# Transformer block: adaptive norm, gated linear attention, Fourier mixing and feed-forward

A Trainium2 kernel in Tile, and a series of changes to it. Each change is traced through the code, then its result is given.

The kernel works on nine 128-row tiles in three groups: `zmm` projects the normalised input and interleaves the `gla` generators, `dft` does the Fourier mixing, `out_mm` projects and adds the residual, and `ffn` runs the convolutional feed-forward. Each fp32 operand of `mm3` is split into a high and a low `F32R` part, and `mm3` accumulates three products on TensorE into PSUM. ScalarE, VectorE and GpSimd split operands, normalise and apply gates, while DMAs bring in weights and pass intermediates through DRAM tiles. In `ffn`, `up` makes the activation pair for each of 22 row blocks, `down` accumulates it into three `acc` tiles, and `post` normalises and stores the result. The scheduler derives its waits from tile accesses and hands out a pool's slots per tag in the order of first writes.

## The inputs

The reference program's inputs, by name, type and shape:

~~~text
x_prompt: float32 [1, 128, 1024]
x_sample: float32 [1, 1024, 1024]
state_gla: float32 [1, 1, 2, 4, 64, 128]
c: float32 [1, 1024]
c_ctx: float32 [1024]
g_pre_mix: float32 [1, 1024]
g_post_mix: float32 [1, 1024]
g_pre_ffn: float32 [1, 1024]
g_post_ffn: float32 [1, 1024]
w_ada: float32 [1, 1024, 6144]
b_ada: float32 [1, 6144]
w_in: float32 [1, 1024, 2080]
w_gate_f: float32 [1, 16, 256]
b_gate_f: float32 [1, 256]
w_gate_b: float32 [1, 16, 256]
b_gate_b: float32 [1, 256]
g_gla: float32 [1, 128]
w_out: float32 [1, 1024, 1024]
w_up: float32 [1, 1024, 5632]
conv_w: float32 [1, 3, 5632]
conv_b: float32 [1, 5632]
w_down: float32 [1, 2816, 1024]
~~~

## The kernel

This version passes the check below. Parts that the changes do not touch are left out, as marked.

~~~python
import math
from collections import deque
from contextlib import ExitStack
import numpy as np
import concourse.bass as bass
import concourse.mybir as mybir
import concourse.tile as tile
F32 = mybir.dt.float32
F32R = mybir.dt.float32r
BF16 = mybir.dt.bfloat16
I32 = mybir.dt.int32
AF = mybir.ActivationFunctionType
ALU = mybir.AluOpType
PSUM = bass.MemoryType.PSUM
DRAM = bass.MemoryType.DRAM
P = 128
D = 1024
KT = D // P
NT = 9
NG = 3
GT = 3
GN = GT * P
HEADS = 4
DFF = 2816
NK = DFF // P
EPS = 1e-6
IN_COLS = 2080
C_F, C_Q, C_K, C_V, C_A, C_G = 0, 512, 768, 1024, 1536, 1568
NV = C_G - C_V
ROWS_A = 68
WR, WB, HB, DB, UB = 6, 5, 10, 3, 3
ZSHARE, ASHARE = 4, 2
_ = None
ORDER = [3, _, _, 0, _, _, _, _, 0, 0, 1, 1, 0, 1, 2, 2, 0, 0, 2, 1, 1, 1, 2, 2, 2]
ORDER_END = 16
CW_ROWS = 88
YK, GK = 3, 5
XI, LI, FN = 7, 4, 8
LAST = 3
class Background:
    def __init__(self):
        self.queue = deque()
    def add(self, gen):
        self.queue.append(gen)
    def tick(self, n=1):
        while n > 0 and self.queue:
            try:
                next(self.queue[0])
                n -= 1
            except StopIteration:
                self.queue.popleft()
    def drain(self):
        while self.queue:
            self.tick()
def steps(nk, ni, tail=2):
    tail = min(tail, nk)
    for k in range(nk - tail):
        for i in range(ni):
            yield k, i
    for i in range(ni):
        for k in range(nk - tail, nk):
            yield k, i
class K:
    def __init__(self, tc, io, outs):
        self.tc = tc
        self.nc = tc.nc
        self.io = io
        self.outs = outs
        self.st = tc.nc.scalar
        self.nw = 0
        self.bg = Background()
        self.slow = Background()
    def hi(self, out, src, eng="a"):
        nc = self.nc
        if eng == "a":
            nc.scalar.copy(out, src)
        elif eng == "p":
            nc.gpsimd.tensor_scalar(out, src, 1.0, 0.0, op0=ALU.mult, op1=ALU.add)
        else:
            nc.vector.tensor_copy(out, src)
    def lo(self, out, src, hi, eng="v"):
        e = self.nc.vector if eng == "v" else self.nc.gpsimd
        e.tensor_tensor(out=out, in0=src, in1=hi.bitcast(F32), op=ALU.subtract)
    def wsplit(self, wh, wl, w, share):
        self.nw += 1
        self.split(wh, wl, w, el="p" if self.nw % share == 0 else "v")
    def split(self, out_hi, out_lo, src, eh="a", el="v"):
        self.hi(out_hi, src, eh)
        self.lo(out_lo, src, out_hi, el)
    def mm3(self, out, ah, al, bh, bl, first, last):
        mm = self.nc.tensor.matmul
        mm(out, ah, bh, start=first, stop=False)
        mm(out, ah, bl, start=False, stop=False)
        mm(out, al, bh, start=False, stop=last)
    def rstd(self, pool, ss, n, scale):
        nc = self.nc
        r = pool.tile([P, n], F32, tag="rstd", name="rstd", bufs=4)
        nc.vector.tensor_scalar(r, ss, scale, EPS, op0=ALU.mult, op1=ALU.add)
        nc.gpsimd.tensor_tensor(out=r, in0=r, in1=self.neghalf[:, :n], op=ALU.pow)
        return r
    def run(self):
        tc, nc, io = self.tc, self.nc, self.io
        pool = lambda es, name, **kw: es.enter_context(tc.tile_pool(name=name, reuse_waits="tile", **{"bufs": 1, **kw}))
        with ExitStack() as es:
            self.c = c = pool(es, "const")
            self.hx = pool(es, "hx")
            self.dr = pool(es, "dram", space=DRAM)
            dram = lambda n, w: [self.dr.tile([P, w], F32, name=f"{n}{t}") for t in range(NT)]
            self.d_x1 = dram("dx1_", D)
            self.d_gz, self.d_o, self.d_q = (dram(n, 512) for n in ("dgz", "do", "dq"))
            self.d_zf = self.dr.tile([P, NT, 512], F32, name="dzf")
            self.d_g = self.dr.tile([4, D], F32, name="dgates")
            self.constants()
            self.d_y = self.dr.tile([P, HEADS, NT * P], F32, name="dy")
# ... lines 115 to 121 left out
            def swap():
                ega.close()
                self.dc = pool(edc, "dftc")
            self.swap = swap
            with ExitStack() as e1:
# ... lines 127 to 129 left out
                self.gla_setup()
                first = self.ada_first()
                next(first)
                self.slow.add(self.ada_rest())
                self.zmm(0, first)
                for g in range(1, NG):
                    self.zmm(g)
                self.slow.drain()
            self.bg.drain()
            with ExitStack() as e2:
# ... lines 140 to 142 left out
                for t in (8, 7, 6):
                    self.bg.add(self.final(t, self.gb))
                self.dft()
                self.bg.drain()
# ... lines 147 to 157 left out
            for g in (2, 1, 0):
                if g:
                    for t in (3 * g - 1, 3 * g - 2, 3 * g - 3):
                        self.bg.add(self.final(t, self.ob))
                else:
                    self.bg.add(self.norm2(2))
                self.out_mm(g)
            eoa.close()
# ... lines 166 to 170 left out
            self.fr = pool(es, "ffnr", side="right")
            self.fp = pool(es, "ffn", side="right")
            for g in (2, 1, 0):
                self.ffn(g)
    def constants(self):
        nc, c, io = self.nc, self.c, self.io
        self.rc = c.tile([16, P], F32, name="rc")
        self.ra = c.tile([49, P], F32, name="ra")
# ... lines 179 to 182 left out
        self.ident = c.tile([P, P], F32, name="ident")
# ... lines 184 to 187 left out
        self.neghalf = c.tile([P, 4], F32, name="neghalf")
        nc.gpsimd.memset(self.neghalf, -0.5)
        self.cw = c.tile([P, 4, 44], F32, name="cw")
        self.cols = c.tile([P, 49], F32, name="cols")
        self.AB = c.tile([P, 2, 2, 2, KT], F32, name="AB")
    def gla_setup(self):
        nc, io, ga, gb, mid = self.nc, self.io, self.ga, self.gb, self.mid
        self.d0 = ga.tile([P, HEADS, P + 1], F32, name="d0")
        nc.vector.memset(self.d0, 1.0)
        nc.vector.memset(self.d0[:, :, 0:1], 0.0)
        self.maskf = gb.tile([P, P], I32, name="maskf")
        self.dbl = gb.tile([P, P], F32, name="dbl")
        self.qd = [gb.tile([P, HEADS, 2, P], F32R, name=f"q{n}") for n in "hl"]
        for q in self.qd:
            nc.gpsimd.memset(q.bitcast(F32), 0.0)
        self.sgn = ga.tile([P, 2], F32, name="sgn")
        nc.gpsimd.memset(self.sgn[0:64, 0:1], 1.0 / 16)
        nc.gpsimd.memset(self.sgn[0:64, 1:2], -1.0 / 16)
        nc.gpsimd.memset(self.sgn[64:128, 0:1], -1.0 / 16)
        nc.gpsimd.memset(self.sgn[64:128, 1:2], 1.0 / 16)
        self.ones = ga.tile([P, 1], F32, name="ones")
        nc.gpsimd.memset(self.ones, 1.0)
        self.zh = ga.tile([P, GN], F32R, name="zh")
        self.zl = ga.tile([P, GN], F32R, name="zl")
        nc.gpsimd.memset(self.zh.bitcast(F32)[0:64], 0.0)
        nc.gpsimd.memset(self.zh.bitcast(F32)[0:1], 1.0)
        nc.gpsimd.memset(self.zl.bitcast(F32)[0:64], 0.0)
        self.sk = [mid.tile([P, HEADS, P], F32, name=f"sk{t}") for t in range(1, NT)]
        self.sk.insert(0, None)
        self.fac = [mid.tile([P, 3, HEADS], F32, name=f"fac{t}") for t in range(NT)]
        self.wg = ga.tile([P, HEADS, P], F32, tag="E", name="wg")
        nc.gpsimd.memset(self.wg, 0.0)
    def gla_loads(self):
        nc, io, ga, wg = self.nc, self.io, self.ga, self.wg
        for o, s in ((0, "f"), (1, "b")):
            hs = slice(64 * o, 64 * o + 64)
            for base in (64, 96):
                nc.sync.dma_start(wg[base + 16 * o:base + 16 + 16 * o, :, hs],
                                  io["w_gate_" + s].rearrange("o r (h d) -> (o r) h d", d=64))
            nc.sync.dma_start(wg[0:1, :, hs], io["b_gate_" + s].rearrange("o (h d) -> o h d", d=64))
        self.wgh = ga.tile([P, HEADS, P], F32R, name="wgh")
        self.wgl = ga.tile([P, HEADS, P], F32R, name="wgl")
# ... lines 230 to 234 left out
    def wtile(self, n=512, first=False):
        zw = self.zw
        if first:
            tag = ("kt", "kh", "vh", "kl", "ah", "vl", "al", "wr")[self.nw % 8]
            bufs = WR if tag == "wr" else 3 if tag[0] == "v" else 2
            w = (zw if tag == "wr" else self.gb).tile([P, n], F32, tag=tag, name="wr", bufs=bufs)
        else:
            w = zw.tile([P, n], F32, tag="wr", name="wr", bufs=WR)
        wh = zw.tile([P, n + 32 if n > 512 else n], F32R, tag="wh", name="wh", bufs=WB)
        wl = zw.tile([P, 512], F32R, tag="wl", name="wl", bufs=WB)
        return w, wh, wl
    def ada_setup(self):
        nc, c, io, zw = self.nc, self.c, self.io, self.zw
        self.load_pc(zw)
        ps = self.pm.tile([P, 512], F32, tag="m", name="ps_c")
        nc.tensor.transpose(ps[:, :16], self.rc, self.ident[:16, :16])
        sc = zw.tile([P, 2, KT], F32, name="sc")
        nc.scalar.activation(sc, ps[:, :16].rearrange("p (s k) -> p s k", s=2), AF.Silu)
        self.sil = st = zw.tile([P, 4 * KT + P], F32R, name="st")
        nc.gpsimd.memset(st.bitcast(F32), 0.0)
        for s in range(2):
            nc.scalar.copy(st[:, s:4 * KT:4], sc[:, s, :])
        for s in range(2):
            nc.vector.tensor_tensor(out=st[:, 2 + s:4 * KT:4], in0=sc[:, s, :],
                                    in1=st[:, s:4 * KT:4].bitcast(F32), op=ALU.subtract)
        self.sel = zw.tile([4, 2], F32, name="sel")
        nc.scalar.dma_start(self.sel, io["k_sel"])
    def ada_half(self, col, res):
        nc, zw = self.nc, self.zw
        first = col < 2 * D
        early = col % D == 0 and first
        acc = (self.pz if early else self.pm).tile([P, 512], F32, tag="z" if early else "m", name="ada")
        for k in range(KT):
            w, wh, wl = self.wtile(first=first)
            nc.sync.dma_start(w, self.io["w_ada"][0, k * P:(k + 1) * P, col:col + 512])
            self.wsplit(wh, wl, w, 1 << 30 if first else ASHARE)
            nc.tensor.matmul(acc, self.sil[:, 4 * k:4 * k + P], wh, start=k == 0, stop=False)
            nc.tensor.matmul(acc, self.sil[:, 4 * k:4 * k + P], wl, start=False, stop=k == KT - 1)
            if k < KT - 1:
                yield
        r = zw.tile([4, 512], F32, tag="adar", name="adar", bufs=1)
        nc.scalar.copy(r, acc[0:4, :])
        res.append(r)
    def modulate(self, which, base, n, bcol, gcol):
        nc = self.nc
        ks = slice(4 * n, 4 * n + 4)
        for what in (1, 0):
            res = []
            yield from self.ada_half(base + what * D + n * 512, res)
            pp = self.pm.tile([P, 512], F32, tag="m", name="ps_col")
# ... lines 285 to 295 left out
    def gate(self, i, p):
        nc, io, zw = self.nc, self.io, self.zw
        for n in range(2):
# ... lines 299 to 301 left out
            gq, gb = (zw.tile([2, 512], F32, tag=n, name=n, bufs=1) for n in ("gq", "gb"))
            nc.sync.dma_start(gq, io["g_post_ffn" if i else "g_post_mix"][:, o:o + 512].to_broadcast([2, 512]))
            nc.sync.dma_start(gb, io["b_ada"][:, p * D + o:p * D + o + 512].to_broadcast([2, 512]))
            pp = self.pm.tile([P, 512], F32, tag="m", name="ps_g")
# ... lines 306 to 310 left out
    def ada_first(self):
        nc = self.nc
        for n in range(2):
            for i, _ in enumerate(self.modulate(0, 0, n, 0, 32)):
# ... lines 315 to 317 left out
                if n == 0 and i == LI:
                    for dst, src in self.late:
                        nc.sync.dma_start(dst, src)
                    ps = self.pm.tile([P, 512], F32, tag="m", name="ps_c")
# ... lines 322 to 328 left out
    def ada_rest(self):
        nc, io = self.nc, self.io
        cwr = io["conv_w"].rearrange("o j (k p) -> (o j k) p", p=P)
        cr = [self.zw.tile([CW_ROWS, P], F32, tag="stg", name=f"cr{i}", bufs=2) for i in range(2)]
# ... lines 333 to 335 left out
        for i in range(2):
            ps = self.pm.tile([P, 512], F32, tag="m", name="ps_cw")
# ... lines 338 to 344 left out
    def load_gates(self, i, pool):
        nc = self.nc
        self.G = []
        for s in range(2):
            g = pool.tile([P, D], F32, name=f"G{s}")
            nc.sync.dma_start(g, self.d_g[2 * i + s:2 * i + s + 1, :].to_broadcast([P, D]))
            self.G.append(g)
    def normalise(self, x):
        nc = self.nc
        junk = self.hx.tile([P, D], BF16, tag="junk", name="junk", bufs=1)
        ss = self.hx.tile([P, 1], F32, tag="ss", name="ss", bufs=4)
        nc.scalar.activation(junk, x, AF.Square, accum_out=ss)
        return self.rstd(self.hx, ss, 1, 1.0 / D)
    def to_h(self, xs, g, which, pool, tag, k, hp):
        nc = self.nc
        pp = pool.tile([P, 512], F32, tag=tag, name="ps_x")
# ... lines 361 to 363 left out
        hk = hp.tile([P, GN], F32R, tag="hh", name="hh", bufs=nb)
        lk = hp.tile([P, GN], F32R, tag="hl", name="hl", bufs=nb)
        raw = self.hx.tile([P, GN], F32, tag="hraw", name="hraw", bufs=2)
        A = self.AB[:, which, 0]
        B = self.AB[:, which, 1]
# ... lines 369 to 373 left out
    def load_pc(self, pool):
        self.pc = pool.tile([P, 512], F32, name="pc")
        self.nc.sync.dma_start(self.pc, self.io["k_pc"])
    def xtile(self, t, pool, x):
# ... lines 378 to 383 left out
        if t < 3 and pool is self.zw:
            pr = self.gb.tile([P, 512], F32, tag=("at", "kv")[i], name="pr", bufs=1)
        else:
            pr = pool.tile([P, 512], F32, tag="pr", name="pr", bufs=1)
# ... lines 388 to 392 left out
    def xload(self, g):
        nc = self.nc
        self.xs = xs = []
        for t in range(3 * g, 3 * g + 3):
            x = self.hx.tile([P, D], F32, tag="x", name="x", bufs=3)
            self.xtile(t, self.zw, x)
            r = self.normalise(x)
            nc.vector.tensor_scalar(x, x, r, None, op0=ALU.mult)
            xs.append(x)
    def xprep(self, g):
        self.hnext = []
        for k in range(KT):
            self.hnext.append(self.to_h(self.xs, g, 0, self.pm, "m", k, self.hx))
            yield
    def zmm(self, g, first=None):
# ... lines 408 to 426 left out
        def tick(new):
            if new:
                self.bg.tick()
                self.slow.tick()
        acc = [self.pz.tile([P, 512], F32, tag="z", name="zv") for _ in range(4)]
        get = weights(C_V, NV)
        v = [None] * 3
        for k, i in steps(KT, 4):
# ... lines 435 to 456 left out
            else:
                vh = gb.tile([P, 512], F32R, tag="vh", name="vh", bufs=3)
                vl = gb.tile([P, 512], F32R, tag="vl", name="vl", bufs=3)
# ... lines 460 to 464 left out
        def run(order):
            for i in order:
                if callable(i):
                    i()
                elif i is not None:
                    next(gl[i])
                yield
# ... lines 472 to 476 left out
        acc = [self.pz.tile([P, GN], F32, tag="z", name="zqk") for _ in range(4)]
        get = weights(C_Q, 512)
        for k, i in steps(KT, 4):
# ... lines 480 to 483 left out
            if k == KT - 1:
                if i == 0:
                    qk += [ga.tile([P, HEADS, GN], F32, tag=f"qk{j}", name=f"qk{j}") for j in range(2)]
# ... lines 487 to 497 left out
        for name, col in (("f", C_F), ("g", C_G)):
# ... lines 499 to 501 left out
            acc = [self.pz.tile([P, 512], F32, tag="z", name="zt") for _ in range(3)]
            get = weights(col, 512)
            for k, i in steps(KT, 3):
# ... lines 505 to 513 left out
                if name == "g":
                    st = zw.tile([P, 512], F32, tag="stg", name="stg", bufs=2)
                    nc.scalar.activation(st, acc[i], AF.Silu)
                    self.st.dma_start(self.d_gz[t], st)
                else:
                    st = zw.tile([P, 512], F32, tag="stg", name="stf", bufs=2)
                    nc.scalar.copy(st, acc[i])
                    self.st.dma_start(self.d_zf[:, t, :], st)
    def decays(self):
        nc = self.nc
        self.u = u = self.ga.tile([P, 3, HEADS, P + 1], F32, tag="u", name="u")
# ... lines 525 to 527 left out
        y = self.ga.tile([P, 3, HEADS, P], F32, tag="qk1", name="y")
        for h in range(HEADS):
            py = self.pm.tile([P, GN], F32, tag="m", name="ps_y")
# ... lines 531 to 537 left out
    def gla(self, t, dec, qk, v):
# ... lines 539 to 542 left out
        def tmp(tag, dt=F32, bufs=2):
            gp = self.ga if tag in ("E", "ep") else self.gb
            return gp.tile(H3, dt, tag=tag, name=tag, bufs=bufs)
        def bc(col, rows=slice(0, P)):
            n = rows.stop - rows.start
            return col[rows, :, None].to_broadcast([n, HEADS, P])
        fl = lambda a: a.rearrange("p h d -> p (h d)")
        cs = self.ga.tile([P, HEADS, P + 1], F32, tag="cs", name="cs", bufs=1)
# ... lines 551 to 554 left out
        E = tmp("E", bufs=1)
# ... lines 556 to 581 left out
        for h in range(0, HEADS, 2):
            ps = self.pm.tile([P, 2, 2, P], F32, tag="m", name="ps_a")
# ... lines 584 to 592 left out
        po = self.pm.tile(H3, F32, tag="m", name="ps_o")
# ... lines 594 to 598 left out
        else:
            x = self.hx.tile([P, D], F32, tag="x", name="ox", bufs=3).rearrange("p (j h d) -> p j h d", j=2, h=HEADS)
# ... lines 601 to 604 left out
        pk = self.pm.tile(H3, F32, tag="m", name="ps_k")
# ... lines 606 to 610 left out
        pv = self.pm.tile(H3, F32, tag="m", name="ps_v")
# ... lines 612 to 625 left out
    def states(self, t, s):
        nc = self.nc
        b = slice(64, 128)
        bc = lambda col, r: col[r, :, None].to_broadcast([r.stop - r.start, HEADS, P])
        sk, fac = self.sk, self.fac[t]
        if t > 1:
            nc.gpsimd.tensor_tensor(out=s[b], in0=sk[t][b], in1=bc(fac[:, 2, :], b), op=ALU.mult)
            nc.gpsimd.tensor_tensor(out=sk[t - 1][b], in0=s[b], in1=sk[t - 1][b], op=ALU.add)
        nc.gpsimd.tensor_tensor(out=s, in0=sk[t], in1=bc(fac[:, 0, :], slice(0, P)), op=ALU.mult)
    def dft_constants(self):
        nc, io, dc = self.nc, self.io, self.dc
        def const(src, shape, name):
            raw = self.zw.tile(shape, F32, tag="wr", name=name + "r", bufs=WR)
            nc.sync.dma_start(raw, src)
            h = dc.tile(shape, F32R, name=name + "h")
            l = dc.tile(shape, F32R, name=name + "l")
            self.split(h, l, raw)
            return h, l
# ... lines 644 to 652 left out
    def dft(self):
        nc, io, dp = self.nc, self.io, self.dp
        H3 = [P, HEADS, P]
        def psum(shape):
            return self.pd.tile(shape, F32, tag="d", name="ps_d")
        csp, cd, ce, co = self.csp, self.cd, self.ce, self.co
        def tmp(tag, dt=F32R, bufs=2):
            return dp.tile(H3, dt, tag=tag, name=tag, bufs=bufs)
        def load(h):
            z = dp.tile([P, 8, P], F32, tag="zs", name="zs", bufs=2)
            nc.sync.dma_start(z, self.d_zf[:, 1:, h * P:(h + 1) * P])
            return z
# ... lines 665 to 678 left out
        qs = dp.tile([P, HEADS, 64], F32, tag="qs", name="qsp", bufs=2)
        nc.scalar.copy(qs, pq)
        yp = dp.tile(H3, F32, tag="ys", name="yp", bufs=2)
        nc.vector.tensor_copy(yp[:, :, 0:65:64], pp[:, :, 0:65:64])
        nc.vector.tensor_tensor(out=yp[:, :, 1:64], in0=pp[:, :, 1:64], in1=qs[:, :, 1:64], op=ALU.subtract)
        nc.vector.tensor_tensor(out=yp[:, :, 127:64:-1], in0=pp[:, :, 1:64], in1=qs[:, :, 1:64], op=ALU.add)
        self.st.dma_start(self.d_y[:, :, 0:P], yp)
        pend = None
        def second(h, odd, ah, al, y):
            half = slice(256, 512)
            ps = psum([P, 512])
            self.mm3(ps[:, :256], cd[0][:, 0, :], cd[1][:, 0, :], ah[:, :256], al[:, :256], True, True)
            self.mm3(ps[:, half], cd[0][:, 1, :], cd[1][:, 1, :], ah[:, half], al[:, half], True, True)
            pp = ps[:, :256]
            if not odd:
                ny = psum([P, 2])
                self.mm3(ny, cd[0][:, 0, :], cd[1][:, 0, :], ah[:, 256:258], al[:, 256:258], True, True)
            qs = dp.tile([P, 256], F32, tag="qs", name="qs", bufs=2)
            nc.scalar.copy(qs, ps[:, half])
            if odd:
                nc.vector.tensor_tensor(out=y[:, 1:512:2], in0=pp[:, 0:256], in1=qs, op=ALU.subtract)
                nc.vector.tensor_tensor(out=y[:, 1023:512:-2], in0=pp[:, 0:256], in1=qs, op=ALU.add)
                self.st.dma_start(self.d_y[:, h, P:], y)
            else:
                nc.vector.tensor_copy(y[:, 0:1], pp[:, 0:1])
                nc.vector.tensor_copy(y[:, 512:513], ny[:, 0:1])
                nc.vector.tensor_tensor(out=y[:, 2:512:2], in0=pp[:, 1:256], in1=qs[:, 1:256], op=ALU.subtract)
                nc.vector.tensor_tensor(out=y[:, 1022:512:-2], in0=pp[:, 1:256], in1=qs[:, 1:256], op=ALU.add)
        for h in range(HEADS):
            z = zs[h]
            if h in (1, 2):
                zs.append(load(h + 1))
            y = dp.tile([P, 1024], F32, tag="ys", name="ys", bufs=2)
            for odd in range(2):
                m = co if odd else ce
                e = tmp("e", F32)
                (nc.vector if odd else nc.gpsimd).tensor_tensor(out=e, in0=z[:, 0:4, :], in1=z[:, 4:8, :],
                                        op=ALU.subtract if odd else ALU.add)
                if not odd:
                    f = tmp("ee", F32, 1)
                    for p, op in enumerate((ALU.add, ALU.subtract)):
                        nc.vector.tensor_tensor(out=f[:, 2 * p:2 * p + 2], in0=e[:, 0:2], in1=e[:, 2:4], op=op)
                    e = f
# ... lines 722 to 724 left out
                ah = dp.tile([P, 512], F32R, tag="abh", name="abh", bufs=2)
                al = dp.tile([P, 512], F32R, tag="abl", name="abl", bufs=2)
                if odd:
                    for t in range(4):
                        self.mm3(pa, eh[:, t, :], el[:, t, :], *m[t], t == 0, t == 3)
                    self.split(ah, al, pa)
                else:
                    for p in range(2):
                        for t in range(2):
                            self.mm3(pa[:, p * 256:p * 256 + 256], eh[:, 2 * p + t, :], el[:, 2 * p + t, :],
                                     *(a[:, t * 256:t * 256 + 256] for a in m[p]), t == 0, t == 1)
                    pick = lambda a: a.rearrange("p (c two) -> p two c", two=2)
                    self.split(pick(ah), pick(al), pa.rearrange("p (two c) -> p two c", two=2))
                if pend is not None:
                    second(*pend)
                if h > 0:
                    self.bg.tick(2)
                pend = (h, odd, ah, al, y)
        second(*pend)
    def final(self, t, op):
# ... lines 745 to 747 left out
        names = {} if op is not self.gb else dict(
            gz="kh", fo="kl", fq="at", sh="ah", sl="al", fqh="kth", fql="ktl", sq="kv", st="st")
        def tmp(tag, dt=F32, bufs=2):
            tag = names.get(tag, tag)
            if names:
                bufs = 1 if tag in ("at", "kth", "ktl", "kv", "st") else 2
            return op.tile(H3, dt, tag=tag, name=tag, bufs=bufs)
        i = t % 3
        if i == 2:
            self.mxn = [[self.hx.tile([P, GN], F32R, tag=n, name=n, bufs=HB) for _ in range(HEADS)]
# ... lines 758 to 762 left out
        if t > 0:
            st = tmp("st", bufs=1)
            self.states(t, st)
            q = tmp("fq")
            nc.sync.dma_start(fl(q), self.d_q[t])
            sh, sl, qh, ql = (tmp(n, F32R, 1) for n in ("sh", "sl", "fqh", "fql"))
            self.split(sh, sl, st)
            self.split(qh, ql, q)
            yield
            ps = self.pu.tile(H3, F32, tag=self.utag, name="ps_i")
            for h in range(HEADS):
                self.mm3(ps[:, h, :], qh[:, h, :], ql[:, h, :], sh[:, h, :], sl[:, h, :], True, True)
            nc.vector.tensor_tensor(out=o, in0=ps, in1=o, op=ALU.add)
        sq = tmp("sq", BF16, 1)
        ss = self.hx.tile([P, HEADS], F32, tag="ss4", name="ss4", bufs=3)
        for h in range(HEADS):
            nc.scalar.activation(sq[:, h, :], o[:, h, :], AF.Square, accum_out=ss[:, h:h + 1])
        r = self.rstd(self.hx, ss, HEADS, 1.0 / P)
        for h in range(HEADS):
            nc.vector.scalar_tensor_tensor(gz[:, h, :], o[:, h, :], r[:, h:h + 1], gz[:, h, :],
                                           op0=ALU.mult, op1=ALU.mult)
        yield
        pt = self.pu.tile(H3, F32, tag=self.utag, name="ps_t")
        for h in range(HEADS):
            nc.tensor.transpose(pt[:, h, :], gz[:, h, :], self.ident)
        s = slice(i * P, (i + 1) * P)
        for h in range(HEADS):
            gain = self.cols[:, 48:49]
            nc.scalar.activation(mx[0][h][:, s], pt[:, h, :], AF.Copy, scale=gain)
            nc.vector.scalar_tensor_tensor(mx[1][h][:, s], pt[:, h, :], gain, mx[0][h][:, s].bitcast(F32),
                                           op0=ALU.mult, op1=ALU.subtract)
        yield
    def wide(self, src, cache, k):
        nc, wd = self.nc, self.wd
        new = k not in cache
        if new:
            w = wd.tile([P, D], F32, tag="dr", name="dr", bufs=2)
            nc.sync.dma_start(w, src[k * P:(k + 1) * P, :])
            wh = wd.tile([P, D], F32R, tag="dh", name="dh", bufs=DB)
            wl = wd.tile([P, D], F32R, tag="dl", name="dl", bufs=DB)
            self.split(wh, wl, w)
            cache[k] = (wh, wl)
        return cache[k], new
    def out_mm(self, g):
        nc, io, op = self.nc, self.io, self.oa
        mx = self.mxn
        acc = [self.pa.tile([P, 2, 512], F32, tag="acc", name="acc") for _ in range(3)]
        yh, yl = (op.tile([P, HEADS, GN], F32R, tag=f"y{j}", name=f"y{j}", bufs=1) for j in range(2))
        order = [4, 5, 6, 7, 0, 1, 2, 3]
        for k, i in steps(KT, 3):
            kk = order[k]
            if kk not in self.wout:
                w = self.wo.tile([P, D], F32, tag="or", name="or", bufs=2)
                nc.sync.dma_start(w, io["w_out"][0, kk * P:(kk + 1) * P, :])
                self.wout[kk] = [self.wo.tile([P, D], F32R, name=f"o{n}{kk}") for n in "hl"]
                self.split(*self.wout[kk], w)
            wh, wl = self.wout[kk]
            if k == YK and i == 0:
                for h in range(HEADS):
                    yr = op.tile([P, GN], F32, tag="yr", name="yr", bufs=2)
                    nc.sync.dma_start(yr, self.d_y[:, h, g * GN:(g + 1) * GN])
                    self.split(yh[:, h, :], yl[:, h, :], yr)
            if k == GK and i == 0 and g == NG - 1:
                self.load_gates(0, op)
                self.load_pc(op)
            s = slice(i * P, (i + 1) * P)
            if kk < 4:
                ah, al = yh[:, kk, s], yl[:, kk, s]
            else:
                ah, al = mx[0][kk - 4][:, s], mx[1][kk - 4][:, s]
            for n in range(2):
                ns = slice(n * 512, n * 512 + 512)
                self.mm3(acc[i][:, n, :], ah, al, wh[:, ns], wl[:, ns], k == 0, k == KT - 1)
            if i == 0:
                self.bg.tick(2)
            if k == KT - 1:
                t = 3 * g + i
                hx = g == 2 or g == 1 and i == 0
                x = (self.hx if hx else op).tile([P, D], F32, tag="x", name="xr", bufs=3 if hx else 2)
                self.xtile(t, op, x)
                self.post(op, acc[i], x, self.G[0 if t == 0 else 1], self.d_x1[t])
        self.bg.drain()
    def post(self, pool, acc, x, G, dst, add="p", st=None):
        st = st or self.st
        nc = self.nc
        fa = acc.rearrange("p n c -> p (n c)")
        r = self.normalise(fa)
        y = pool.tile([P, D], F32, tag="yo", name="yo", bufs=1)
        nc.vector.scalar_tensor_tensor(y, fa, r, G, op0=ALU.mult, op1=ALU.mult)
        (nc.gpsimd if add == "p" else nc.vector).tensor_tensor(out=x, in0=y, in1=x, op=ALU.add)
        st.dma_start(dst, x)
    def norm2(self, g):
        nc = self.nc
        xs = []
        for t in range(3 * g, 3 * g + 3):
            x = self.hx.tile([P, D], F32, tag="x", name="x", bufs=3)
            self.tc.keep_in_program_order(nc.sync.dma_start(x, self.d_x1[t]))
            r = self.normalise(x)
            nc.vector.tensor_scalar(x, x, r, None, op0=ALU.mult)
            xs.append(x)
            yield
        self.hnext = []
        hp = self.fp if g == 1 else self.hx
        for k in range(KT):
            self.hnext.append(self.to_h(xs, g, 1, self.pu, "u", k, hp))
            yield
    def ffn(self, g):
        nc, io, fp = self.nc, self.io, self.fp
        w_up, w_down = io["w_up"][0], io["w_down"][0]
        h = self.hnext
        acc = [self.pa.tile([P, 2, 512], F32, tag="acc", name="acc") for _ in range(3)]
        def up(kk, raws, j):
            res = []
            for half in range(2):
                idx = half * NK + kk
                wh = self.fu.tile([P, KT, P], F32R, tag="uh", name="uh", bufs=UB)
                wl = self.fu.tile([P, KT, P], F32R, tag="ul", name="ul", bufs=UB)
                self.split(wh, wl, raws[half][:, :, j * P:(j + 1) * P], eh="a" if half else "p")
                pu = self.pu.tile([P, GN], F32, tag="u", name="ps_u")
                for k in range(KT):
                    self.mm3(pu, wh[:, k, :], wl[:, k, :], *h[k], k == 0, k == KT - 1)
                t1 = fp.tile([P, GN], F32, tag=f"t{half}", name=f"t{half}", bufs=2)
                cwc = lambda n: self.cw[:, n, idx:idx + 1]
                nc.scalar.activation(t1, pu, AF.Identity, bias=cwc(3), scale=cwc(1))
                pv = pu.rearrange("p (s c) -> p s c", c=64)
                tv = t1.rearrange("p (s c) -> p s c", c=64)
                for n, dst, src in ((0, slice(1, 64), slice(0, 63)), (2, slice(0, 63), slice(1, 64))):
                    nc.vector.scalar_tensor_tensor(tv[:, :, dst], pv[:, :, src], cwc(n), tv[:, :, dst],
                                                   op0=ALU.mult, op1=ALU.add)
                if g == 0:
                    nc.vector.scalar_tensor_tensor(t1[:, 64:65], pu[:, 63:64], cwc(0), t1[:, 64:65],
                                                   op0=ALU.mult, op1=ALU.add)
                    nc.vector.scalar_tensor_tensor(t1[:, 63:64], pu[:, 64:65], cwc(2), t1[:, 63:64],
                                                   op0=ALU.mult, op1=ALU.add)
                res.append(t1)
            val, gate = res
            nc.scalar.activation(gate, gate, AF.Silu)
            a = fp.tile([P, GN], F32, tag="a", name="a", bufs=2)
            nc.vector.tensor_tensor(out=a, in0=val, in1=gate, op=ALU.mult)
            ah = fp.tile([P, GN], F32R, tag="ah", name="ah", bufs=4)
            al = fp.tile([P, GN], F32R, tag="al", name="al", bufs=4)
            self.split(ah, al, a)
            return ah, al
        cache = {}
        acts = {}
        def down(kk, i):
            (wh, wl), _ = self.wide(w_down, cache, kk)
            ah, al = acts[kk]
            s = slice(i * P, (i + 1) * P)
            for n in range(2):
                ns = slice(n * 512, n * 512 + 512)
                self.mm3(acc[i][:, n, :], ah[:, s], al[:, s], wh[:, ns], wl[:, ns], kk == 0, kk == NK - 1)
        for kk in range(NK):
            j = kk % 2
            if j == 0:
                raws = []
                for half in range(2):
                    raw = self.fr.tile([P, KT, 2 * P], F32, tag=f"ur{half}", name=f"ur{half}", bufs=2)
                    o = half * DFF + kk * P
                    nc.sync.dma_start(raw, w_up[:, o:o + 2 * P].rearrange("(k p) c -> p k c", p=P))
                    raws.append(raw)
            acts[kk] = up(kk, raws, j)
            if g == 2 and kk == 1:
                self.load_gates(1, fp)
            if 0 < kk < NK - LAST + 1:
                for i in range(3):
                    down(kk - 1, i)
            if kk == 8 and g:
                self.bg.add(self.norm2(g - 1))
            if kk >= 8:
                self.bg.tick()
        self.bg.drain()
        for i in range(3):
            t = 3 * g + i
            x = fp.tile([P, D], F32, tag="x1", name="x1", bufs=3)
            nc.sync.dma_start(x, self.d_x1[t])
            for kk in range(NK - LAST, NK):
                down(kk, i)
            dst = self.outs[0] if t == 0 else self.outs[1][(t - 1) * P:t * P, :]
            self.post(fp, acc[i], x, self.G[0 if t == 0 else 1], dst, "v" if g == 0 else "p",
                      nc.sync if g == 0 else None)
def _constants():
    f = np.float32
    quarter = D // 4
    omega = (f(1.0) / (f(10000.0) ** (np.arange(quarter, dtype=f) / f(quarter)))).astype(f)
    emb = lambda n: (lambda a: np.concatenate([np.sin(a), np.cos(a)], axis=-1).astype(f))(
        np.arange(n, dtype=f)[:, None] * omega)
# ... lines 950 to 971 left out
    sel = np.array([[1, 0], [0, 1], [1, 0], [0, 1]])
    return {
        "k_ident": np.eye(P, dtype=f), "k_pr": pr, "k_pc": np.concatenate([pc, pc]),
        "k_mask": (j <= i).astype(np.int32), "k_dbl": (1 + (j == i)).astype(f), "k_cse": cse.astype(f),
# ... lines 976 to 978 left out
def kernel(**inputs):
    import concourse.bacc as _bacc
    from concourse.bass_utils import run_bass_kernel_spmd as _run
    nc = _bacc.Bacc("TRN2", target_bir_lowering=False, num_devices=1)
    arrays, io = {}, {}
    def give(name, a):
        a = np.ascontiguousarray(a)
        arrays[f"in_{name}_dram"] = a
        io[name] = nc.dram_tensor(f"in_{name}_dram", a.shape, mybir.dt.from_np(a.dtype), kind="ExternalInput").ap()
# ... lines 988 to 996 left out
    outs = [nc.dram_tensor(f"out_{i}_dram", s, F32, kind="ExternalOutput").ap() for i, s in enumerate(shapes)]
    with tile.TileContext(nc, schedule_with_timeline_sim=True) as tc:
        K(tc, io, outs).run()
    r = _run(nc, [arrays], core_ids=[0])
    yp, ys, st = (np.asarray(r.results[0][f"out_{i}_dram"]) for i in range(3))
    st = st.reshape(2, 64, HEADS, P).transpose(0, 2, 1, 3).reshape(1, 1, 2, HEADS, 64, P)
    return yp.reshape(1, P, D), ys.reshape(1, 1024, D), np.ascontiguousarray(st)
~~~

## The check

Each version is built for the chip and then run in the instruction-level simulator with its race detector on. The run must end, and the outputs must be finite and agree with the reference within bounds. A version can fail by a data race (a PSUM bank conflict among them), a semaphore race, a deadlock, NaN or inf, wrong values, a read of memory that it has not written, or a refusal by the build. The simulator fills memory that was never written with NaN and refuses most reads of bytes that still belong to an earlier tile. Tile gives a tile its slot at its first write; tiles of one tag take their slots in the order in which the code first writes them, while other ready work may be reordered; a deadlock over slots is found when the kernel is built.

## Change 1, to the kernel above

~~~diff
--- before.py
+++ after.py
@@ -36,7 +36,7 @@
 CW_ROWS = 88
 YK, GK = 3, 5
 XI, LI, FN = 7, 4, 8
-LAST = 3
+LAST = 2
 class Background:
     def __init__(self):
         self.queue = deque()
@@ -87,9 +87,11 @@
     def split(self, out_hi, out_lo, src, eh="a", el="v"):
         self.hi(out_hi, src, eh)
         self.lo(out_lo, src, out_hi, el)
-    def mm3(self, out, ah, al, bh, bl, first, last):
+    def mm3(self, out, ah, al, bh, bl, first, last, pin=False):
         mm = self.nc.tensor.matmul
-        mm(out, ah, bh, start=first, stop=False)
+        m = mm(out, ah, bh, start=first, stop=False)
+        if pin:
+            self.tc.keep_in_program_order(m)
         mm(out, ah, bl, start=False, stop=False)
         mm(out, al, bh, start=False, stop=last)
     def rstd(self, pool, ss, n, scale):
@@ -851,6 +853,23 @@
         nc.vector.scalar_tensor_tensor(y, fa, r, G, op0=ALU.mult, op1=ALU.mult)
         (nc.gpsimd if add == "p" else nc.vector).tensor_tensor(out=x, in0=y, in1=x, op=ALU.add)
         st.dma_start(dst, x)
+    def post_halves(self, pool, acc, x, G, dst):
+        nc = self.nc
+        junk = self.hx.tile([P, D], BF16, tag="junk", name="junk", bufs=1)
+        ss = self.hx.tile([P, 2], F32, name="ssh")
+        r = self.hx.tile([P, 1], F32, tag="rstd", name="rstd", bufs=4)
+        y = pool.tile([P, D], F32, tag="yo", name="yo", bufs=1)
+        half = [slice(0, 512), slice(512, D)]
+        for n in range(2):
+            nc.scalar.activation(junk[:, half[n]], acc[:, n, :], AF.Square, accum_out=ss[:, n:n + 1])
+        nc.vector.tensor_scalar(r, ss[:, 0:1], 1.0 / D, EPS, op0=ALU.mult, op1=ALU.add)
+        nc.vector.scalar_tensor_tensor(r, ss[:, 1:2], 1.0 / D, r, op0=ALU.mult, op1=ALU.add)
+        nc.gpsimd.tensor_tensor(out=r, in0=r, in1=self.neghalf[:, :1], op=ALU.pow)
+        for n, st in enumerate((nc.scalar, nc.sync)):
+            c = half[n]
+            nc.vector.scalar_tensor_tensor(y[:, c], acc[:, n, :], r, G[:, c], op0=ALU.mult, op1=ALU.mult)
+            (nc.vector if n else nc.gpsimd).tensor_tensor(out=x[:, c], in0=y[:, c], in1=x[:, c], op=ALU.add)
+            st.dma_start(dst[:, c], x[:, c])
     def norm2(self, g):
         nc = self.nc
         xs = []
@@ -905,13 +924,13 @@
             return ah, al
         cache = {}
         acts = {}
-        def down(kk, i):
+        def down(kk, i, pin=False, ns=range(2)):
             (wh, wl), _ = self.wide(w_down, cache, kk)
             ah, al = acts[kk]
             s = slice(i * P, (i + 1) * P)
-            for n in range(2):
-                ns = slice(n * 512, n * 512 + 512)
-                self.mm3(acc[i][:, n, :], ah[:, s], al[:, s], wh[:, ns], wl[:, ns], kk == 0, kk == NK - 1)
+            for n in ns:
+                cs = slice(n * 512, n * 512 + 512)
+                self.mm3(acc[i][:, n, :], ah[:, s], al[:, s], wh[:, cs], wl[:, cs], kk == 0, kk == NK - 1, pin)
         for kk in range(NK):
             j = kk % 2
             if j == 0:
@@ -932,12 +951,21 @@
             if kk >= 8:
                 self.bg.tick()
         self.bg.drain()
+        for kk in range(NK - LAST, NK - 1):
+            for i in range(2):
+                down(kk, i, g == 0)
         for i in range(3):
             t = 3 * g + i
             x = fp.tile([P, D], F32, tag="x1", name="x1", bufs=3)
             nc.sync.dma_start(x, self.d_x1[t])
-            for kk in range(NK - LAST, NK):
-                down(kk, i)
+            if g == 0 and i == 2:
+                for n in range(2):
+                    for kk in range(NK - LAST, NK):
+                        down(kk, i, True, (n,))
+                self.post_halves(fp, acc[i], x, self.G[1], self.outs[1][(t - 1) * P:t * P, :])
+                continue
+            for kk in range(NK - 1 if i < 2 else NK - LAST, NK):
+                down(kk, i, g == 0)
             dst = self.outs[0] if t == 0 else self.outs[1][(t - 1) * P:t * P, :]
             self.post(fp, acc[i], x, self.G[0 if t == 0 else 1], dst, "v" if g == 0 else "p",
                       nc.sync if g == 0 else None)
~~~

The change sets `LAST` to 2, regroups the closing `down` calls, pins the first matmul of each such `mm3` for `g == 0`, and finishes the last tile by column halves through `post_halves`. Two things are to be checked: whether the pinned matmuls can run in code order without waiting on a slot freed later, and whether `post_halves` reads each half of `acc[2]` only once its sum is complete.

`m = mm(out, ah, bh, start=first, stop=False)` is followed at once by `self.tc.keep_in_program_order(m)`, before the other two products are traced, so a pinned matmul stands behind earlier code only. With `NK` 22, the main loop sums rows 0 to 19; the pinned order is row 20 for tiles 0 and 1, row 21 for both, then tile 2. With `DB` 3, row 20's `dh`/`dl` pair takes row 17's slots and row 21's takes row 18's, last read at `kk` 18 and 19. `acts[21]` takes the slots of `acts[17]`. Every wait points backward in the code, so no circle forms.

Each `acc[2][:, n, :]` holds 512 fp32 values, one 2 KiB bank. Half 0 receives rows 20 and 21 before half 1 does, and its `Square` depends on those writes. By the Trainium skill's page "PSUM — Partial Sum Buffer", accesses to different banks do not collide. `r` needs both columns of `ss`, so both scaled halves follow both complete sums.

Verdict: it passes the check.

Result: the version passed the check.

## Change 2, to the kernel above

~~~diff
--- before.py
+++ after.py
@@ -36,7 +36,6 @@
 CW_ROWS = 88
 YK, GK = 3, 5
 XI, LI, FN = 7, 4, 8
-LAST = 3
 class Background:
     def __init__(self):
         self.queue = deque()
@@ -851,6 +850,23 @@
         nc.vector.scalar_tensor_tensor(y, fa, r, G, op0=ALU.mult, op1=ALU.mult)
         (nc.gpsimd if add == "p" else nc.vector).tensor_tensor(out=x, in0=y, in1=x, op=ALU.add)
         st.dma_start(dst, x)
+    def post_halves(self, pool, acc, x, G, dst):
+        nc = self.nc
+        junk = self.hx.tile([P, D], BF16, tag="junk", name="junk", bufs=1)
+        ss = self.hx.tile([P, 2], F32, name="ssh")
+        r = self.hx.tile([P, 1], F32, tag="rstd", name="rstd", bufs=4)
+        y = pool.tile([P, D], F32, tag="yo", name="yo", bufs=1)
+        half = [slice(0, 512), slice(512, D)]
+        for n in range(2):
+            nc.scalar.activation(junk[:, half[n]], acc[:, n, :], AF.Square, accum_out=ss[:, n:n + 1])
+        nc.vector.tensor_scalar(r, ss[:, 0:1], 1.0 / D, EPS, op0=ALU.mult, op1=ALU.add)
+        nc.vector.scalar_tensor_tensor(r, ss[:, 1:2], 1.0 / D, r, op0=ALU.mult, op1=ALU.add)
+        nc.gpsimd.tensor_tensor(out=r, in0=r, in1=self.neghalf[:, :1], op=ALU.pow)
+        for n, st in enumerate((nc.scalar, nc.sync)):
+            c = half[n]
+            nc.vector.scalar_tensor_tensor(y[:, c], acc[:, n, :], r, G[:, c], op0=ALU.mult, op1=ALU.mult)
+            (nc.vector if n else nc.gpsimd).tensor_tensor(out=x[:, c], in0=y[:, c], in1=x[:, c], op=ALU.add)
+            st.dma_start(dst[:, c], x[:, c])
     def norm2(self, g):
         nc = self.nc
         xs = []
@@ -924,7 +940,7 @@
             acts[kk] = up(kk, raws, j)
             if g == 2 and kk == 1:
                 self.load_gates(1, fp)
-            if 0 < kk < NK - LAST + 1:
+            if 0 < kk < NK - 1:
                 for i in range(3):
                     down(kk - 1, i)
             if kk == 8 and g:
@@ -936,8 +952,8 @@
             t = 3 * g + i
             x = fp.tile([P, D], F32, tag="x1", name="x1", bufs=3)
             nc.sync.dma_start(x, self.d_x1[t])
-            for kk in range(NK - LAST, NK):
-                down(kk, i)
+            down(NK - 2, i)
+            down(NK - 1, i)
             dst = self.outs[0] if t == 0 else self.outs[1][(t - 1) * P:t * P, :]
             self.post(fp, acc[i], x, self.G[0 if t == 0 else 1], dst, "v" if g == 0 else "p",
                       nc.sync if g == 0 else None)
~~~

The change removes `LAST`, leaves two row blocks instead of three for the closing loop of `ffn`, and adds a method `post_halves`. Two things are to be checked: whether every `kk` from 0 to `NK - 1` is accumulated exactly once into each `acc[i]`, and whether `dh`, `dl`, `ah` and `al` slots are released in an order that the code's first writes can follow.

`if 0 < kk < NK - 1:` with `NK` 22 admits `kk` 1 to 20, and each trip calls `down(kk - 1, i)` for three tiles, which covers rows 0 to 19. The closing loop calls `down(NK - 2, i)` and `down(NK - 1, i)`, rows 20 and 21, once per tile. Each `acc[i]` therefore receives 22 rows, each once, with start at row 0 and stop at row 21. Each half is 512 fp32 values, one whole bank, so starting one half clears no written bits of the other.

A row's `dh`/`dl` pair is first written by `down(kk, 0)` through `wide`. Of three slots, row 20 takes row 17's and row 21 takes row 18's, last read at trips 18 and 19; tiles 1 and 2 find both rows in `cache`. `ah` and `al` have four slots: `acts[21]` takes those of `acts[17]`, last read at trip 18. All these releases stand earlier in the code. `post_halves` is never called and adds no tile.

Verdict: it passes the check.

Result: the version passed the check.

## Change 3, on top of change 1

~~~diff
--- before.py
+++ after.py
@@ -36,7 +36,7 @@
 CW_ROWS = 88
 YK, GK = 3, 5
 XI, LI, FN = 7, 4, 8
-LAST = 2
+LAST = 3
 class Background:
     def __init__(self):
         self.queue = deque()
@@ -958,12 +958,6 @@
             t = 3 * g + i
             x = fp.tile([P, D], F32, tag="x1", name="x1", bufs=3)
             nc.sync.dma_start(x, self.d_x1[t])
-            if g == 0 and i == 2:
-                for n in range(2):
-                    for kk in range(NK - LAST, NK):
-                        down(kk, i, True, (n,))
-                self.post_halves(fp, acc[i], x, self.G[1], self.outs[1][(t - 1) * P:t * P, :])
-                continue
             for kk in range(NK - 1 if i < 2 else NK - LAST, NK):
                 down(kk, i, g == 0)
             dst = self.outs[0] if t == 0 else self.outs[1][(t - 1) * P:t * P, :]
~~~

The change sets `LAST` back to 3 and removes the branch that finished the last tile through `post_halves`, so every tile ends with `down` and `post`. Two things are to be checked: whether the `dh`/`dl` and `ah`/`al` tiles of three row blocks remain held until tile 2 reads them, and whether the pinned matmuls can issue in code order without a circular wait.

`if 0 < kk < NK - LAST + 1:` now admits `kk` 1 to 19, so the main loop sums rows 0 to 18. The tail adds rows 19 and 20 for tiles 0 and 1, row 21 for each of them, then rows 19, 20 and 21 for tile 2: 22 rows per tile, each once. Three `dh`/`dl` pairs fill `DB` 3 slots, taken from rows 16, 17 and 18, whose last reads end at trip 19. No fourth pair is written before tile 2's reads in that group. `ah` and `al` have four slots, and rows 18 to 21 occupy them, so all three rows stay held.

`mm3` pins `m` right after it is traced, before its two followers, so the order kept for `m` names only earlier instructions. Its operands are written earlier, and each slot it needs is released by earlier reads. The first unissued instruction in the code thus never waits on a later one, and no circle exists. `post` reads each `acc[i]` after that tile's row 21.

Verdict: it passes the check.

Result: the version passed the check.
